# A change to a kernel

A Trainium2 kernel in Tile. Each change is traced through the code before it is run; then its result is given, and at the end why.

## The inputs

From the reference program:

~~~python
D_MODEL = 1024
BATCH = 1
SEQ = 256
DEPTH = 2
GRID_W = 64
CTX_LEN = 256
Q_BLOCK = 128
ROPE_BASE = 10000.0
NORM_EPS = 1e-6
SUBLN_EPS = 1e-5
A_HEADS = 4
A_DIM = 64
A_WIDTH = A_HEADS * 2 * A_DIM
A_COLS = 3 * A_WIDTH
B_HEADS = 4
B_NOPE = 64
B_ROPE = 32
B_VDIM = 64
B_Q_RANK = 192
B_KV_RANK = 128
B_WIDTH = B_HEADS * B_VDIM
B_COLS = B_Q_RANK + B_KV_RANK + B_ROPE
C_HEADS = 4
C_DIM = 64
C_WIDTH = C_HEADS * C_DIM
C_DECAY_LORA = 64
C_ICLR_LORA = 64
C_GATE_LORA = 128
C_GN_EPS = 64e-5
C_COLS = 3 * C_WIDTH + 2 * C_DECAY_LORA + 2 * C_ICLR_LORA + C_GATE_LORA
D_MIX = A_WIDTH + B_WIDTH + C_WIDTH
N_IN = A_COLS + B_COLS + C_COLS
IN_SPLITS = [A_COLS, A_COLS + B_COLS]
C_SPLITS = [int(s) for s in np.cumsum([C_WIDTH, C_WIDTH, C_WIDTH, C_DECAY_LORA, C_DECAY_LORA, C_ICLR_LORA, C_ICLR_LORA])]
D_FF = 256 * ((8 * D_MODEL // 3 + 255) // 256)
kernel_name = "hybrid_dit_diffattn_mla_rwkv7_block"
F32 = jnp.float32
~~~

The reference program's inputs, by name, type and shape:

~~~text
x: float32 [1, 256, 1024]
c: float32 [1, 1024]
ctx: float32 [1, 256, 1024]
c_ctx: float32 [1024]
ada_w: float32 [2, 1024, 6144]
ada_b: float32 [2, 6144]
mix_pre_g: float32 [2, 1024]
mix_post_g: float32 [2, 1024]
ffn_pre_g: float32 [2, 1024]
ffn_post_g: float32 [2, 1024]
w_in: float32 [2, 1024, 3040]
w_out: float32 [2, 1024, 1024]
lam_q1: float32 [2, 64]
lam_k1: float32 [2, 64]
lam_q2: float32 [2, 64]
lam_k2: float32 [2, 64]
a_subln_g: float32 [2, 128]
b_q_norm_g: float32 [2, 192]
b_w_q_up: float32 [2, 192, 384]
b_kv_norm_g: float32 [2, 128]
b_w_kv_up: float32 [2, 128, 512]
c_mu_prev: float32 [2, 1152]
c_mu_next: float32 [2, 1152]
c_w0: float32 [2, 2, 256]
c_w2: float32 [2, 2, 64, 256]
c_a0: float32 [2, 2, 256]
c_a2: float32 [2, 2, 64, 256]
c_g2: float32 [2, 128, 256]
c_k_k: float32 [2, 256]
c_k_a: float32 [2, 256]
c_r_k: float32 [2, 4, 64]
c_gn_g: float32 [2, 256]
c_gn_b: float32 [2, 256]
ffn_w_up: float32 [2, 1024, 5632]
ffn_conv_w: float32 [2, 3, 5632]
ffn_conv_b: float32 [2, 5632]
ffn_w_down: float32 [2, 2816, 1024]
~~~

## The kernel

This version passes the check below. Parts that the changes do not touch are left out, as marked.

~~~python
import math
from contextlib import ExitStack
import numpy as np
import concourse.bass as bass
import concourse.tile as tile
from concourse import mybir
from concourse._compat import with_exitstack
F32 = mybir.dt.float32
F32R = mybir.dt.float32r
I32 = mybir.dt.int32
AF = mybir.ActivationFunctionType
ALU = mybir.AluOpType
AX = mybir.AxisListType
PSUM = bass.MemoryType.PSUM
DRAM = bass.MemoryType.DRAM
P = 128
DM = 1024
KT = DM // P
SQ = 256
NL = 2
DFF = 2816
NFF = DFF // P
N_IN = 3040
EPS = 1e-6
SUBLN_EPS = 1e-5
GN_EPS = 64e-5
DECAY = math.exp(-0.5)
CTX, LAT = 0, 1
_PP = {}
# ... lines 30 to 37 left out
NPP = _n
_CC = {}
# ... lines 40 to 46 left out
NCC = _n
def _constants():
    c = np.zeros((P, NCC), np.float32)
    def put(name, a):
        lo, hi = _CC[name]
        c[: a.shape[0], lo:hi] = a
    p = np.arange(P)
    put("ident", np.eye(P, dtype=np.float32))
    put("ones2", (p[:, None] // 64 == p[None, :] // 64).astype(np.float32))
    put("scan", np.tile((np.arange(256) % 64 != 0).astype(np.float32), (P, 1)))
    s = (p % 64)[:, None]
    i = np.arange(64)[None, :]
    mask = np.concatenate([s < i, s <= i, s < i, s <= 63 - i], axis=1)
    put("mask", mask.astype(np.float32))
    h = ((p % 32) // 16)[:, None]
    put("par", (h == np.arange(2)[None, :]).astype(np.float32))
    rows = (np.arange(SQ) // 64).astype(np.float32)
    cols = (np.arange(SQ) % 64).astype(np.float32)
    for d, cn, sn in ((64, "cosa", "sina"), (32, "cosb", "sinb")):
        nf = d // 4
        inv = (np.float32(10000.0) ** (-np.arange(nf, dtype=np.float32) / np.float32(nf))).astype(np.float32)
        f = p % d
        axis, half, j = f // (2 * nf), (f % (2 * nf)) // nf, f % nf
        pos = np.where(axis[:, None] == 0, rows[None, :], cols[None, :])
        ang = (pos * inv[j][:, None]).astype(np.float32)
        put(cn, np.cos(ang).astype(np.float32))
        put(sn, np.sin(ang).astype(np.float32) * np.where(half == 0, -1.0, 1.0).astype(np.float32)[:, None])
    put("sel", (p[:, None] % 32 == np.arange(2)[None, :]).astype(np.float32))
    put("hsel", (p[:, None] // 64 == np.arange(2)[None, :]).astype(np.float32))
    return c
@with_exitstack
def tile_trunk(ctx: ExitStack, tc, A, out):
    nc = tc.nc
    sb = ctx.enter_context(tc.tile_pool(name="sb", bufs=1))
    psp = ctx.enter_context(tc.tile_pool(name="psp", bufs=1, space=PSUM))
    drp = ctx.enter_context(tc.tile_pool(name="drp", bufs=1, space=DRAM))
    uid = [0]
    def nm(s):
        uid[0] += 1
        return f"{s}_{uid[0]}"
    BUFS = dict(h=8, hc=4, hl=4, otc=4, otl=4, wrs=8, wrm=3, whm=3, wlm=3, wro=4, who=4, wlo=4, wra=6, wrf=3, whf=4, wlf=4, at=3, c4=14, d4=14, rk=4, xsc=1, xsd=1, xn=2, nf=4, dg=2, ar=2, gv=2, pa=6, oh=2, sh=2, ob=1, stc=2, std=2, xt=4, gt=2, qk=4, va=2, bm=3, lx=1, wx=1, vb=1, bq=3, pc=4)
    def T(tag, shape, dt=F32, pool=None):
        return sb.tile(shape, dt, tag=tag, name=nm(tag), bufs=BUFS[tag])
    PB = dict(g=2, acc=4, r=2)
    def PS(tag):
        return psp.tile([P, 512], F32, tag=tag, name=nm(tag), bufs=PB[tag])
    V, S, G, TE = nc.vector, nc.scalar, nc.gpsimd, nc.tensor
    RING = 4096 - (NCC + 2 * NPP + 16 + 256 + 1024 + 192 + 48 + 24)
    ILV = False
    PRE = 2
    TAIL_O = 4
    TAIL_F = 3
    LAG = 2
    LCH = 6
    ORD = 2
    NPER = 4096
    pers = sb.tile([P, NPER], F32, tag="pers", name="pers", bufs=1)
    poff = [0]
    def keep(n):
        poff[0] += n
        assert poff[0] <= NPER
        return pers[:, poff[0] - n : poff[0]]
    cst = keep(NCC)
    NFIRST = _CC["sel"][1]
    nc.sync.dma_start(out=cst[:, 0:NFIRST], in_=A["cst"][:, 0:NFIRST])
    def C(name):
        lo, hi = _CC[name]
        return cst[:, lo:hi]
    def after(ins, first):
        if first is not None:
            tc.add_manual_dep(
                ins.ins, first.ins.name,
                mybir.DependencyInfo(mybir.DependencyClass.Sync, mybir.DependencyReason.DATA), reason="late load",
            )
    ident = C("ident")
    pps = []
    for l in range(NL):
        pps.append(keep(NPP))
    nc.sync.dma_start(out=pps[0], in_=A["pp"][0])
    def PPc(l, name, i=None, n=None):
        lo, hi = _PP[name]
        if i is None:
            return pps[l][:, lo:hi]
        return pps[l][:, lo + i : lo + i + (n or 1)]
    x_t = [None] * 4
    x_dram = [drp.tile([P, DM], F32, tag=f"xd{i}", name=f"xd{i}") for i in range(4)]
    def load_x(j, first=False, late=None):
        x_t[j] = T("xt", [P, DM])
        if first:
            src = (A["ctx"] if j < 2 else A["x"])[0, (j % 2) * P : (j % 2 + 1) * P, :]
        else:
            src = x_dram[j]
        after(nc.sync.dma_start(out=x_t[j], in_=src), late)
    ring = keep(RING)
    rpos = [0]
    def tiny(n, dt=F32):
        if rpos[0] + n > RING:
            rpos[0] = 0
        rpos[0] += n
        return ring[:, rpos[0] - n : rpos[0]]
    def rsqrt(v, n):
        y, xh, t = tiny(n), tiny(n), tiny(n)
        V.tensor_scalar(y.bitcast(I32), v.bitcast(I32), -0.5, float(0x5F3759DF), ALU.mult, ALU.add)
        V.tensor_scalar(xh, v, -0.5, None, ALU.mult)
        for _ in range(3):
            V.tensor_tensor(t, y, xh, ALU.mult)
            V.tensor_tensor(t, t, y, ALU.mult)
            V.scalar_tensor_tensor(y, t, 1.5, y, ALU.add, ALU.mult)
        return y
    phase = ["s", None, 0]
    def split(full, tag, shape):
        h = T(tag[0], shape, F32R)
        lo = T(tag[1], shape, F32R)
        return h, lo
    def wload(src, a):
        ph = phase[0]
        raw = T("wr" + ph, [P, 1024])
        n = a * src.shape[-1]
        dma = nc.sync.dma_start(out=raw[:, :n].rearrange("p (a b) -> p a b", a=a), in_=src)
        if phase[2] < BUFS["wr" + ph]:
            after(dma, phase[1])
            phase[2] += 1
        return raw, ph
    def wgroup(src, a, b, loaded=None):
        n = a * b
        raw, ph = loaded or wload(src, a)
        h = T("wh" + ph, [P, 1024], F32R)
        lo = T("wl" + ph, [P, 1024], F32R)
        S.activation(h[:, :n], raw[:, :n], AF.Copy)
        V.tensor_tensor(lo[:, :n], raw[:, :n], h.bitcast(F32)[:, :n], ALU.subtract)
        return (
            h[:, :n].rearrange("p (a b) -> p a b", a=a),
            lo[:, :n].rearrange("p (a b) -> p a b", a=a),
        )
    def mm3(ps, lh, rh, start, stop):
        first = TE.matmul(ps, lh[0], rh[0], start=start, stop=False)
        TE.matmul(ps, lh[0], rh[1], start=False, stop=False)
        TE.matmul(ps, lh[1], rh[0], start=False, stop=stop)
        return first
    cc = keep(16).rearrange("p (k c) -> p k c", c=2)
    nc.sync.dma_start(out=cc, in_=A["cc"])
    ca = keep(256).rearrange("p (k c) -> p k c", c=32)
    G.memset(ca, 0.0)
    S.activation(ca[:, :, 0:2], cc, AF.Silu)
    gate_dram = {}
    mods = []
    for l in range(NL):
        mods.append(keep(96).rearrange("p (a b) -> p a b", b=2))
        for g in (2, 5):
            gate_dram[l, g] = drp.tile([2, DM], F32, tag=f"gate{l}{g}", name=f"gate{l}{g}")
    agate = [None, 0]
    saved_phase = [None]
    AT = dict(s="r", m="acc", f="g")
    def ada_chunk(l, ch):
        saved = list(phase)
        saved_phase[0] = phase[0]
        if phase[0] == "m":
            phase[:] = ["a"] + agate
        elif phase[0] == "f":
            phase[:] = ["a", None, 0]
        started = ada_cols(l, ch)
        if saved[0] == "m":
            agate[:] = phase[1:]
        phase[:] = saved
        return started
    def ada_cols(l, ch):
        part = ch // 2
        at = AT[saved_phase[0]]
# ... lines 215 to 226 left out
        rows, pg = rp[:, 0:512], rp[:, 512:1024]
        S.activation(rows, ps, AF.Copy)
        if part in (2, 5):
            half = ch % 2
            name = "mix_post_g" if part == 2 else "ffn_post_g"
            cs = slice(half * 512, half * 512 + 512)
            gb = T("ar", [P, DM])
# ... lines 234 to 236 left out
            TE.matmul(p2[0:2, :], C("sel"), rows, start=True, stop=True)
            V.tensor_tensor(pg[0:2, :], p2[0:2, :], gb[0:2, 0:512], ALU.add)
            V.tensor_tensor(pg[0:2, :], pg[0:2, :], gb[0:2, 512:1024], ALU.mult)
            nc.sync.dma_start(out=gate_dram[l, part][:, cs], in_=pg[0:2, :])
        else:
            p2 = PS(at)
            for j in range(4):
                TE.matmul(p2[:, 2 * j : 2 * j + 2], rows[:, j * P : (j + 1) * P], C("sel"), start=True, stop=True)
            V.tensor_tensor(mods[l][:, ch * 4 : ch * 4 + 4, :], p2[:, 0:8].rearrange("p (a b) -> p a b", b=2),
                            PPc(l, "adab", ch * 4, 4).rearrange("p (a b) -> p a b", b=1).to_broadcast((P, 4, 2)), ALU.add)
        return started
    def modulation(l, base, gname, s):
        col = 1 - s
        sc = tiny(2 * KT)
        V.scalar_tensor_tensor(
            sc[:, 0:KT], mods[l][:, (base + 1) * KT : (base + 2) * KT, col], 1.0, PPc(l, gname), ALU.add, ALU.mult
        )
        V.tensor_copy(sc[:, KT:], mods[l][:, base * KT : (base + 1) * KT, col])
        return sc
    def gate_tile(l, g, s, late):
        t = T("gt", [P, DM])
        after(nc.sync.dma_start(out=t, in_=gate_dram[l, g][1 - s].partition_broadcast(P)), late)
        return t
    def norm_stat(xt, dg):
        junk = T("xn", [P, DM])
        ss = tiny(1)
        S.activation(junk, xt, AF.Square, accum_out=ss)
        v = tiny(1)
        V.tensor_scalar(v, ss, 1.0 / DM, EPS, ALU.mult, ALU.add)
        V.tensor_scalar(dg, ident, rsqrt(v, 1), None, ALU.mult)
    def joint_h():
        hs = []
        for _ in range(KT // 2):
            h, lo = T("h", [P, 2, 512], F32R), T("h", [P, 2, 512], F32R)
            hs.append((h, lo, h.bitcast(F32)))
        return hs, [(hs[k // 2][0][:, k % 2], hs[k // 2][1][:, k % 2]) for k in range(KT)]
    def stream_h(tag):
        ts = [T(tag, [P, 4, SQ], F32R) for _ in range(KT // 2)]
        hs = [(t[:, 0:2], t[:, 2:4], t.bitcast(F32)[:, 0:2]) for t in ts]
        return hs, [(ts[k // 2][:, k % 2], ts[k // 2][:, 2 + k % 2]) for k in range(KT)]
    def norm_mod(hs, xts, dgs, sc, c0, tags):
        cs = slice(c0, c0 + SQ)
        for kp in range(KT // 2):
            ps = PS(tags[kp % len(tags)])
            full = T("nf", [P, 2, 512])
            for i in range(2):
                k = 2 * kp + i
                for j in range(2):
                    TE.matmul(ps[:, i * SQ + j * P : i * SQ + (j + 1) * P], xts[j][:, k * P : (k + 1) * P], dgs[j],
                              start=True, stop=True)
                S.activation(full[:, i, 0:SQ], ps[:, i * SQ : (i + 1) * SQ], AF.Identity,
                             bias=sc[:, KT + k : KT + k + 1], scale=sc[:, k : k + 1])
            h, lo, hf = hs[kp]
            V.tensor_copy(h[:, :, cs], full[:, :, 0:SQ])
            V.tensor_tensor(lo[:, :, cs], full[:, :, 0:SQ], hf[:, :, cs], ALU.subtract)
    def hsl(hk, lo, hi):
        return hk[0][:, lo:hi], hk[1][:, lo:hi]
    class Both:
        def __init__(self, joint=None, streams=None):
            self.joint, self.streams = joint, streams
        def tok(self, k, j):
            if self.joint:
                return hsl(self.joint[k], j * P, (j + 1) * P)
            return hsl(self.streams[j // 2][k], j % 2 * P, (j % 2 + 1) * P)
        def project(self, ps, wg, lo):
            if self.joint:
                parts = [(lo, 512, self.joint, lo)]
            else:
                parts = [(s * SQ, (s + 1) * SQ, self.streams[s], 0) for s in (CTX, LAT) if s * SQ >= lo]
            for c0, c1, hk, h0 in parts:
                for k in range(KT):
                    ins = mm3(ps[:, c0:c1], (wg[0][:, k, :], wg[1][:, k, :]), hsl(hk[k], h0, h0 + c1 - c0), k == 0, k == KT - 1)
            return ins
    def tap3(ps, o, n, wp, wc, wn, bias):
        if bias is None:
            S.activation(o[:, : n * SQ], ps[:, : n * SQ], AF.Identity, scale=wc)
        else:
            S.activation(o[:, : n * SQ], ps[:, : n * SQ], AF.Identity, scale=wc, bias=bias)
        p3 = ps[:, : n * SQ].rearrange("p (s t) -> p s t", t=SQ)
        o3 = o[:, : n * SQ].rearrange("p (s t) -> p s t", t=SQ)
        V.scalar_tensor_tensor(o3[:, :, 1:SQ], p3[:, :, 0 : SQ - 1], wp, o3[:, :, 1:SQ], ALU.mult, ALU.add)
        V.scalar_tensor_tensor(o3[:, :, 0 : SQ - 1], p3[:, :, 1:SQ], wn, o3[:, :, 0 : SQ - 1], ALU.mult, ALU.add)
    prms = [keep(24) for _ in range(NL)]
    sumsq = {(0, CTX): keep(8), (0, LAT): keep(8), (1, LAT): keep(8)}
    sbd = []
    for i in range(2):
        t = keep(512).rearrange("p (d e n) -> p d e n", d=4, e=2)
        G.memset(t, 0.0)
        sbd.append(t)
    def c_weights(l, m):
        c0 = 1888 + m * P
        return A["w_in"][l][:, c0 : c0 + P].rearrange("(k p) c -> p k c", p=P)
    def rwkv(l, lx, w2a2):
        w2, a2, g2 = w2a2[:, 0:256], w2a2[:, 256:512], lx[:, 512:768]
        after(nc.sync.dma_start(out=w2, in_=A["c_w2"][l].rearrange("d r c -> (d r) c")), phase[1])
        after(nc.sync.dma_start(out=a2, in_=A["c_a2"][l].rearrange("d r c -> (d r) c")), phase[1])
        after(nc.sync.dma_start(out=g2, in_=A["c_g2"][l]), phase[1])
        prm = prms[l]
        V.scalar_tensor_tensor(prm[:, 0:9], PPc(l, "mup"), -1.0, PPc(l, "mun"), ALU.mult, ALU.subtract)
        V.tensor_scalar(prm[:, 0:9], prm[:, 0:9], 1.0, None, ALU.add)
        V.tensor_scalar(prm[:, 9:17], pps[l][:, _PP["w0"][0] : _PP["a0"][1]], 0.5, None, ALU.mult)
        V.tensor_scalar(prm[:, 17:19], PPc(l, "ka"), 0.5, None, ALU.mult)
        V.tensor_scalar(prm[:, 19:21], PPc(l, "ka"), -0.5, 1.0, ALU.mult, ALU.add)
        wlal, kT, rT, vT = (T("rk", [P, 2, 512]) for _ in range(4))
        glT = lx[:, 0:512]
        dst = {0: rT[:, 0], 1: rT[:, 1], 2: kT[:, 0], 3: kT[:, 1], 4: vT[:, 0], 5: vT[:, 1],
               6: wlal[:, 0], 7: wlal[:, 1], 8: glT}
        def project(hk, ms, lo, hi, tag, loaded={}):
            n = hi - lo
            for m in ms:
                wg = wgroup(c_weights(l, m), KT, P, loaded.get(m))
                ps = PS(tag)
                for k in range(KT):
                    ins = mm3(ps[:, :n], (wg[0][:, k, :], wg[1][:, k, :]), hk[k], k == 0, k == KT - 1)
                tap3(ps, dst[m][:, lo:hi], n // SQ, PPc(l, "mup", m), prm[:, m : m + 1], PPc(l, "mun", m), None)
                if m == 6:
                    S.activation(wlal[:, 0, lo:hi], wlal[:, 0, lo:hi], AF.Tanh)
            return ins
        state = [None]
        def seq(s, tag, oT):
            state[0] = rwkv_seq(l, s, oT is not None, prm, w2, a2, g2, rT, kT, vT, wlal, glT, state[0], oT, tag)
        return project, seq
    chain = [None, None]
    def rwkv_seq(l, s, want, prm, w2, a2, g2, rT, kT, vT, wlal, glT, state, oT, rt):
        t0 = s * SQ
        c4 = "c4" if s == CTX else "d4"
        ts = slice(t0, t0 + SQ)
        cum = T(c4, [P, 4, SQ])
        ta = T(c4, [P, 4, SQ])
        for dsti, src, wmat, pc in ((cum, wlal[:, 0], w2, 9), (ta, wlal[:, 1], a2, 13)):
            for d in range(2):
                ps = PS(rt)
                rhs = src[d * 64 : (d + 1) * 64, ts]
                if d:
# ... lines 371 to 374 left out
                for pr in range(2):
                    pd = pr * 2 + d
                    S.activation(dsti[:, pd, :], ps[:, pr * SQ : (pr + 1) * SQ], AF.Tanh, scale=0.5,
                                 bias=prm[:, pc + pd : pc + pd + 1])
        V.tensor_scalar(cum, cum, 0.5, 0.5, ALU.mult, ALU.add)
        for pd in range(4):
            V.tensor_tensor_scan(cum[:, pd, :], C("scan"), cum[:, pd, :], 0.0, ALU.mult, ALU.add)
        Pd = T(c4, [P, 4, SQ])
        iP = T(c4, [P, 4, SQ])
        S.activation(Pd, cum, AF.Exp, scale=-DECAY)
        S.activation(iP, cum, AF.Exp, scale=DECAY)
        PC = tiny(16)
# ... lines 387 to 389 left out
        for pr in range(2):
            S.activation(ksq[:, pr, :], kT[:, pr, ts], AF.Square, scale=PPc(l, "kk", pr))
        psn = PS(rt)
        for j in range(2):
            for pr in range(2):
# ... lines 395 to 400 left out
        V.tensor_copy(rne, rn.rearrange("p (j h o) -> p j h o", j=2, o=1).to_broadcast((P, 2, 4, 64)))
        psk = PS(rt)
        for pr in range(2):
            for j in range(2):
# ... lines 405 to 408 left out
        for pr in range(2):
            V.scalar_tensor_tensor(kk[:, pr, :], kT[:, pr, ts], PPc(l, "kk", pr), psk[:, pr * SQ : (pr + 1) * SQ],
                                   ALU.mult, ALU.mult)
        AR = [T(c4, [P, 2, 4, 2, 64]) for _ in range(2)]
        BK = [T(c4, [P, 2, 4, 2, 64]) for _ in range(2)]
        kd = cum
        for pr in range(2):
            S.activation(kd[:, 2 * pr : 2 * pr + 2, :], ta[:, 2 * pr : 2 * pr + 2, :], AF.Identity,
                         scale=prm[:, 17 + pr : 18 + pr], bias=prm[:, 19 + pr : 20 + pr])
        def rev(ap, d):
            return ap[:, ::-1] if d else ap
        def rev3(ap, d):
            return ap[:, :, ::-1] if d else ap
        for d in range(2):
            V.tensor_tensor(kd[:, d::2, :], kd[:, d::2, :], rev3(kT[:, :, ts], d), ALU.mult)
            V.scalar_tensor_tensor(ta[:, d::2, :], ta[:, d::2, :], 1.0, rev3(kk, d), ALU.add, ALU.mult)
        for pr in range(2):
            p2 = slice(2 * pr, 2 * pr + 2)
# ... lines 427 to 431 left out
            for d in range(2):
                pd = 2 * pr + d
                kv = rev(kk[:, pr, :], d).rearrange("p (c i) -> p c i", i=64)
                pv = Pd[:, pd, :].rearrange("p (c i) -> p c i", i=64)
                V.tensor_tensor(AR[pr][:, d, :, 0, 1:64], kv[:, :, 1:64], pv[:, :, 0:63], ALU.mult)
                V.tensor_copy(AR[pr][:, d, :, 0, 0:1], kv[:, :, 0:1])
                if want:
                    rr = rT[:, pr, ts].rearrange("p (c i) -> p c i", i=64)
                    pw = pv
                    if d:
                        rr = rr[:, ::-1, :]
                        pw = pw[:, :, ::-1]
                    V.tensor_tensor(AR[pr][:, d, :, 1, :], rr, pw, ALU.mult)
        if want:
            m = ksq
            V.tensor_tensor(m, kd[:, 0::2, :], kd[:, 1::2, :][:, :, ::-1], ALU.add)
            pb = PS(rt)
            for pr in range(2):
                V.scalar_tensor_tensor(m[:, pr, :], rT[:, pr, ts], PPc(l, "rk", pr), m[:, pr, :], ALU.mult, ALU.mult)
                TE.matmul(pb[:, pr * SQ : (pr + 1) * SQ], C("ones2"), m[:, pr, :], start=True, stop=True)
            V.tensor_tensor(bv, pb.rearrange("p (a b) -> p a b", a=2), vT[:, :, ts], ALU.mult)
        SC = []
# ... lines 454 to 456 left out
        mask4 = C("mask").rearrange("p (r d n) -> p r d n", r=1, d=2)
        ncol = 128 if want else 64
        for c in range(4):
            sc = T(c4, [P, 4, 2, P])
            pe, po = PS(rt), PS(rt)
            for pr in range(2):
                for d in range(2):
                    cs = slice((2 * pr + d) * P, (2 * pr + d) * P + ncol)
                    ar = AR[pr][:, d, c].rearrange("p b i -> p (b i)")[:, 0:ncol]
                    bk = BK[pr][:, d, c].rearrange("p b i -> p (b i)")
                    TE.matmul(pe[:, cs], bk[0:64, :], ar[0:64, :], start=True, stop=True)
                    TE.matmul(po[0:64, cs], bk[64:128, 64:128], ar[64:128, :], start=True, stop=True)
                    TE.matmul(po[64:128, cs], bk[64:128, 0:64], ar[64:128, :], start=True, stop=True)
            for eo, ps in enumerate((pe, po)):
                V.tensor_tensor(sc[:, :, eo, 0:ncol].rearrange("p (r d) n -> p r d n", r=2),
                                ps.rearrange("p (r d n) -> p r d n", r=2, d=2)[:, :, :, 0:ncol],
                                mask4[:, :, :, 0:ncol].to_broadcast((P, 2, 2, ncol)), ALU.mult)
            for q in range(4):
                r0 = q * 32
                b0 = (q % 2) * 32
                S.activation(AB[r0 : r0 + 32, c * 4 : c * 4 + 4, :], sc[r0 : r0 + 32, :, q // 2, b0 : b0 + 32], AF.Copy)
            SC.append(sc)
        bkT = []
        for c2 in range(2):
            bt = T(c4, [P, 2, 4, 2, 64])
            pe, po = PS(rt), PS(rt)
            pe3, po3 = (x.rearrange("p (c d n) -> p c d n", c=2, d=4) for x in (pe, po))
            for ci in range(2):
                c = c2 * 2 + ci
                for pr in range(2):
                    for d in range(2):
                        pd = 2 * pr + d
                        bk = BK[pr][:, d, c].rearrange("p b i -> p (b i)")
                        TE.transpose(pe3[:, ci, pd, :], bk[0:64, :], ident[0:64, 0:64])
                        TE.transpose(po3[0:64, ci, pd, :], bk[64:128, 64:128], ident[64:128, 64:128])
                        TE.matmul(po3[64:128, ci, pd, :], bk[64:128, 0:64], ident[64:128, 64:128], start=True, stop=True)
            S.activation(bt[:, :, :, 0, :], pe3, AF.Copy)
            S.activation(bt[:, :, :, 1, :], po3, AF.Copy)
            bkT.append(bt)
        AL = T(c4, [P, 32, 32])
        t0_ins = V.transpose(AL, AB.rearrange("p (o u) t -> p t o u", o=1).to_broadcast((P, 32, 2, 16)))
        tln = T(c4, [P, 2, 512])
        TL = tln[:, 0].rearrange("p (a b) -> p a b", a=32)
# ... lines 500 to 503 left out
        for si in range(31):
# ... lines 505 to 507 left out
            V.tensor_tensor(t3, AL[:, si + 1 :, si : si + 1].to_broadcast((P, n, w)),
                            TL[:, si : si + 1, 0:w].to_broadcast((P, n, w)), ALU.mult)
            V.tensor_tensor(TL[:, si + 1 :, 0:w], TL[:, si + 1 :, 0:w], t3, ALU.add)
        Tn = tln[:, 1].rearrange("p (m h u) -> p m h u", m=16, h=2)
        V.transpose(Tn.rearrange("p m h u -> p m (h u)"), TL.rearrange("p t m -> p m t"))
        TT = T(c4, [P, 16, 64])
# ... lines 514 to 517 left out
        G.memset(TT[96:128, :, 0:32], 0.0)
        pz = PS(rt).rearrange("p (u j) -> p u j", u=16)
        for c in range(4):
            for pd in range(4):
                u = c * 4 + pd
                for eo in range(2):
                    r0 = eo * 64
                    TE.matmul(pz[r0 + 32 : r0 + 64, u, :], SC[c][r0 : r0 + 32, pd, eo, 32:64],
                              Tn[r0 : r0 + 32, :, :, u].rearrange("p m h -> p (m h)"), start=True, stop=True)
        V.tensor_copy(zs[32:64], pz[32:64])
        S.activation(zs[96:128], pz[96:128], AF.Copy)
        pt = PS(rt).rearrange("p (u j) -> p u j", u=16)
        for u in range(16):
            for eo in range(2):
                r0 = eo * 64
                TE.matmul(pt[r0 : r0 + 32, u, :], zs[r0 + 32 : r0 + 64, u, :], TT[r0 + 32 : r0 + 64, u, 32:64],
                          start=True, stop=True)
        V.tensor_copy(TT[0:32, :, 32:64], pt[0:32])
        S.activation(TT[64:96, :, 32:64], pt[64:96], AF.Copy)
        vy = T(c4, [P, 2, 2, SQ])
        vR = vy[:, 0]
        xst = T("xs" + c4[0], [P, 2, 2, 4, 64])
        V.tensor_copy(vR, vT[:, :, ts][:, :, ::-1])
        if want:
            Y = [vy[:, 1, 0], vy[:, 1, 1]]
        for c in range(4):
            sc = SC[c]
            V.tensor_copy(sc[0:64, 0:2, 0, 0:64], AR[0][0:64, :, c, 0, :])
            V.tensor_copy(sc[0:64, 2:4, 0, 0:64], AR[1][0:64, :, c, 0, :])
            V.tensor_copy(sc[64:128, 0:2, 1, 0:64], AR[0][64:128, :, c, 0, :])
            V.tensor_copy(sc[64:128, 2:4, 1, 0:64], AR[1][64:128, :, c, 0, :])
            suv = T("st" + c4[0], [P, 2, 4, 2, 64])
            SV, UV = suv[:, 0], suv[:, 1]
            pv = PS(rt).rearrange("p (d n) -> p d n", n=64)
            for pr in range(2):
                for d in range(2):
                    src = vR[:, pr, c * 64 : (c + 1) * 64] if d else vT[:, pr, t0 + c * 64 : t0 + (c + 1) * 64]
                    TE.matmul(pv[64:128, 2 * pr + d, :], src[0:64, :], ident[0:64, 0:64], start=True, stop=True)
                    TE.transpose(pv[0:64, 2 * pr + d, :], src[64:128, :], ident[64:128, 64:128])
            for W_ in (SV, UV):
                S.activation(W_[64:128, :, 0, :], pv[64:128, 0:4, :], AF.Copy)
                S.activation(W_[0:64, :, 1, :], pv[0:64, 0:4, :], AF.Copy)
            if state is None:
                after(G.memset(SV[0:64, :, 0, :], 0.0), t0_ins)
                after(G.memset(SV[64:128, :, 1, :], 0.0), t0_ins)
                zero = True
            else:
                V.tensor_copy(SV[0:64, :, 0, :], state[0:64])
                V.tensor_copy(SV[64:128, :, 1, :], state[64:128])
                zero = False
                if want:
                    SB = sbd[c % 2]
                    G.tensor_copy(SB[0:64, :, 0, :], state[0:64])
                    G.tensor_copy(SB[64:128, :, 1, :], state[64:128])
            px = PS(rt).rearrange("p (d n) -> p d n", n=64)
            for pd in range(4):
                for eo in range(2):
                    chain[s] = TE.matmul(px[eo * 64 : eo * 64 + 64, pd, :], sc[:, pd, eo, 0:64], SV[:, pd, eo, :],
                              start=True, stop=True)
            xs, st2 = xst[:, c % 2, 0], xst[:, c % 2, 1]
            V.tensor_copy(xs, px[:, 0:4, :])
            pu = PS(rt).rearrange("p (d n) -> p d n", n=64)
            for pd in range(4):
                for eo in range(2):
                    r0 = eo * 64
                    TE.matmul(pu[r0 : r0 + 64, pd, :], TT[r0 : r0 + 64, c * 4 + pd, :], xs[r0 : r0 + 64, pd, :],
                              start=True, stop=True)
            V.tensor_copy(UV[0:64, :, 0, :], pu[0:64, 0:4, :])
            S.activation(UV[64:128, :, 1, :], pu[64:128, 0:4, :], AF.Copy)
            pdl = PS(rt).rearrange("p (d n) -> p d n", n=64)
            for pd in range(4):
                for eo in range(2):
                    r0 = eo * 64
                    TE.matmul(pdl[r0 : r0 + 64, pd, :], bkT[c // 2][:, c % 2, pd, eo, :], UV[:, pd, eo, :],
                              start=True, stop=True)
            grown = pdl[:, 0:4, :]
            if not zero:
                V.tensor_tensor(st2, grown, state, ALU.add)
                grown = st2
            V.tensor_tensor(st2, grown, PC[:, c * 4 : c * 4 + 4].rearrange("p (d o) -> p d o", o=1).to_broadcast((P, 4, 64)),
                            ALU.mult)
            state = st2
            if want:
                py = PS(rt).rearrange("p (d n) -> p d n", n=64)
                for d in range(2):
                    n = 3 - c if d else c
                    r0 = 64 * (n % 2)
                    for pr in range(2):
                        pd = 2 * pr + d
                        if not zero:
                            TE.matmul(py[r0 : r0 + 64, 2 * pr : 2 * pr + 2, :], AR[pr][:, d, c, 1, :],
                                      SB[:, pd, :, :], start=True, stop=False)
                        for eo in range(2):
                            TE.matmul(py[r0 : r0 + 64, 2 * pr + eo, :], sc[:, pd, eo, 64:128], UV[:, pd, eo, :],
                                      start=zero, stop=zero or eo == 1)
                    yo = Y[n // 2][r0 : r0 + 64, :].rearrange("p (h n) -> p h n", n=64)
                    if c < 2:
                        V.tensor_copy(yo, py[r0 : r0 + 64, 0:4, :])
                    else:
                        V.tensor_tensor(yo, yo, py[r0 : r0 + 64, 0:4, :], ALU.add)
        if not want:
            return state
        pyn = PS(rt)
        for j in range(2):
            st = tiny(24)
            mv = tiny(8)
            for h in range(4):
                V.bn_stats(st[:, 6 * h : 6 * h + 6], Y[j][:, h * 64 : (h + 1) * 64])
                V.bn_aggr(mv[:, 2 * h : 2 * h + 2], st[:, 6 * h : 6 * h + 6])
            v = tiny(4)
            V.tensor_scalar(v, mv[:, 1::2], GN_EPS, None, ALU.add)
            r = rsqrt(v, 4)
            y3 = Y[j].rearrange("p (h n) -> p h n", n=64)
            V.tensor_tensor(y3, y3, mv[:, 0::2].rearrange("p (h o) -> p h o", o=1).to_broadcast((P, 4, 64)), ALU.subtract)
            V.tensor_tensor(y3, y3, r.rearrange("p (h o) -> p h o", o=1).to_broadcast((P, 4, 64)), ALU.mult)
            for pr in range(2):
                TE.transpose(pyn[:, pr * SQ + j * P : pr * SQ + (j + 1) * P], Y[j][:, pr * P : (pr + 1) * P], ident)
        fin = T(c4, [P, 4, SQ])
        sg = fin[:, 0]
        S.activation(sg, glT[:, ts], AF.Tanh, scale=0.5)
        V.tensor_scalar(sg, sg, 0.5, 0.5, ALU.mult, ALU.add)
        pg = PS(rt)
        for pr in range(2):
            TE.matmul(pg[:, pr * SQ : (pr + 1) * SQ], g2[:, pr * P : (pr + 1) * P], sg, start=True, stop=True)
        for pr in range(2):
            yc = fin[:, 1 + pr]
            S.activation(yc, pyn[:, pr * SQ : (pr + 1) * SQ], AF.Identity, scale=PPc(l, "gng", pr), bias=PPc(l, "gnb", pr))
            V.tensor_tensor(yc, yc, bv[:, pr, :], ALU.add)
            V.tensor_tensor(yc, yc, pg[:, pr * SQ : (pr + 1) * SQ], ALU.mult)
            o_split(oT, 6 + pr, 0, SQ, yc)
        return state
    def o_split(oT, k, lo, n, full):
        h, lo_, hf = oT[0][k // 2]
        k2 = k % 2
        V.tensor_copy(h[:, k2, lo : lo + n], full)
        V.tensor_tensor(lo_[:, k2, lo : lo + n], full, hf[:, k2, lo : lo + n], ALU.subtract)
    def o_split2(oT, kp, full):
        h, lo_, hf = oT[0][kp]
        V.tensor_copy(h, full)
        V.tensor_tensor(lo_, full, hf, ALU.subtract)
    SWA = [(i + 16) % 32 for i in range(32)]
    SWB = [i ^ 8 for i in range(32)]
    def rope(o, ps, rows, cos, sin, mask, scale=1.0):
        st = T("sh", [P, 4, 256])
        sh, t = st[:, 0], st[:, 1]
        V.stream_shuffle(sh[rows], ps, mask)
        if scale == 1.0:
            V.tensor_tensor(sh[rows], sh[rows], sin[rows], ALU.mult)
            V.tensor_tensor(t[rows], ps, cos[rows], ALU.mult)
        else:
            V.scalar_tensor_tensor(sh[rows], sh[rows], scale, sin[rows], ALU.mult, ALU.mult)
            V.scalar_tensor_tensor(t[rows], ps, scale, cos[rows], ALU.mult, ALU.mult)
        V.tensor_tensor(o, t[rows], sh[rows], ALU.add)
    def expsm(ps, nk, pr_, sm):
        m = tiny(1)
        V.tensor_reduce(m, ps[:, :nk], axis=AX.X, op=ALU.max, negate=True)
        S.activation(pr_[:, :nk], ps[:, :nk], AF.Exp, bias=m, accum_out=sm)
    def pv(prob, pT, nk, vtiles, rs, o, width, pvt):
        nb = nk // P
        pt = PS(pvt)
        for b in range(nb):
            TE.transpose(pt[:, b * P : (b + 1) * P], prob[:, b * P : (b + 1) * P], ident)
        S.activation(pT[:, :nk], pt[:, :nk], AF.Copy)
        po = PS(pvt)
        for b in range(nb):
            TE.matmul(po[:, :width], pT[:, b * P : (b + 1) * P], vtiles[b], start=(b == 0), stop=(b == nb - 1))
        S.activation(o, po[:, :width], AF.Copy, scale=rs)
    def qtiles(s):
        return [(0, 256, 0), (128, 256, 128)] if s == CTX else [(256, 512, 0), (384, 512, 128)]
    def mla(l, h, bm):
        wq0, wq1, wkv = bm[2][:, 0:384], bm[2][:, 384:768], bm[1][:, 512:1024]
        after(nc.sync.dma_start(out=wq0, in_=A["b_w_q_up"][l, 0:128, :]), phase[1])
        after(nc.sync.dma_start(out=wq1[0:64, :], in_=A["b_w_q_up"][l, 128:192, :]), phase[1])
        after(nc.sync.dma_start(out=wkv, in_=A["b_w_kv_up"][l]), phase[1])
        q0 = 0 if l == 0 else SQ
        pss = [PS("acc") for _ in range(4)]
        for kk in range(4):
            wg = wgroup(A["w_in"][l][kk * 256 : (kk + 1) * 256, 1536:1888].rearrange("(k p) c -> p k c", p=P), 2, 352)
            for k in range(2):
                k8 = kk * 2 + k
                for j in range(4):
                    c0 = 192 if (l and j < 2) else 0
                    mm3(pss[j][:, c0:352], h.tok(k8, j), (wg[0][:, k, c0:], wg[1][:, k, c0:]),
                        k8 == 0, k8 == 7)
# ... lines 702 to 705 left out
        for j in range(4):
            ps = pss[j]
            hasq = not (l and j < 2)
            if j % 2 == 0:
                tk2 = T("pa", [P, 2, 512])
# ... lines 711 to 716 left out
            if hasq:
                V.tensor_scalar(v[:, 0:1], ss[:, 0:1], 1.0 / 192, EPS, ALU.mult, ALU.add)
            V.tensor_scalar(v[:, 1:2], ss[:, 1:2], 1.0 / 128, EPS, ALU.mult, ALU.add)
            if hasq:
                r = rsqrt(v, 2)
                r0, r1 = r[:, 0:1], r[:, 1:2]
                V.tensor_scalar(tk[:, 0:192], ps[:, 0:192], r0, None, ALU.mult)
            else:
                r1 = rsqrt(v[:, 1:2], 1)
            V.tensor_scalar(tk[:, 192:320], ps[:, 192:320], r1, None, ALU.mult)
            V.tensor_copy(tk[:, 320:352], ps[:, 320:352])
            toks.append(tk)
            pt = PS("acc")
            if hasq:
# ... lines 731 to 740 left out
        R = slice(64, 96)
# ... lines 742 to 750 left out
    def mla_attn(l, D, oTs, tag):
        wq0, wq1, wkv, cq0, cq1, ckv, krT, vt = (D[x] for x in ("wq0", "wq1", "wkv", "cq0", "cq1", "ckv", "krT", "vt"))
        q0 = 0 if l == 0 else SQ
        R = slice(64, 96)
        cosb, sinb = C("cosb"), C("sinb")
        obt = T("ob", [P, 4, 256])
        ss = [s for s in (CTX, LAT) if oTs[s]]
        def head(h):
            ps = PS("g")
            TE.matmul(ps[0:96, q0:512], wq0[:, h * 96 : (h + 1) * 96], cq0[:, q0:512], start=True, stop=False)
            TE.matmul(ps[0:96, q0:512], wq1[0:64, h * 96 : (h + 1) * 96], cq1[0:64, q0:512], start=False, stop=True)
            qk = T("bq", [P, 2, 512])
            qT, kT_ = qk[:, 0], qk[:, 1]
            S.activation(qT[0:96, q0:512], ps[0:96, q0:512], AF.Copy)
            rope(qT[R, SQ:512], ps[R, SQ:512], R, cosb, sinb, SWB)
            pk = PS("g")
            TE.matmul(pk[0:64, :], wkv[:, h * 128 : h * 128 + 64], ckv, start=True, stop=True)
            S.activation(kT_[0:64, :], pk[0:64, :], AF.Copy)
            V.tensor_copy(kT_[R, :], krT[R, :])
            for s in ss:
                for i, (qc, nk, oc) in enumerate(qtiles(s)):
                    pa = T("pa", [P, 2, 512])
                    ps = PS("g")
# ... lines 774 to 780 left out
        def end():
            for s in ss:
                pt = PS(tag)
                for pr in range(2):
                    for i in range(2):
                        TE.transpose(pt[:, pr * SQ + i * P : pr * SQ + (i + 1) * P],
                                     obt[:, s * 2 + i, pr * P : (pr + 1) * P], ident)
                o_split2(oTs[s], 2, pt.rearrange("p (a b) -> p a b", a=2))
        return head, end
    def diff_head(l):
# ... lines 791 to 799 left out
        V.tensor_tensor(nlam, el[:, 1:2], el[:, 0:1], ALU.subtract)
        V.tensor_scalar(nlam, nlam, -lam_init, None, ALU.add)
        gsub = prms[l][:, 22:23]
        V.tensor_scalar(gsub, PPc(l, "sub"), 1.0 - lam_init, None, ALU.mult)
        return nlam, gsub
    def diff_v(l, h):
        pss = [PS("acc") for _ in range(4)]
        for kk in range(4):
            wg = wgroup(A["w_in"][l][kk * 256 : (kk + 1) * 256, 1024:1536].rearrange("(k p) c -> p k c", p=P), 2, 512)
            for k in range(2):
                k8 = kk * 2 + k
                for j in range(4):
                    mm3(pss[j], h.tok(k8, j), (wg[0][:, k, :], wg[1][:, k, :]), k8 == 0, k8 == 7)
        vt = [T("va", [P, 2, 512]) for _ in range(2)]
        for j in range(4):
            S.activation(vt[j // 2][:, j % 2], pss[j], AF.Copy)
        return vt
    def diff_qk(l, hh, h):
        cosa, sina = C("cosa"), C("sina")
        qk = T("qk", [P, 2, 512])
        for i, (c0, lo) in enumerate(((512 + h * P, 0), (h * P, 0 if l == 0 else SQ))):
            scale = 0.125 if i else 1.0
            wg = wgroup(A["w_in"][l][:, c0 : c0 + P].rearrange("(k p) c -> p k c", p=P), KT, P)
            ps = PS("g")
            agate[:] = [hh.project(ps, wg, lo), 0]
            t = qk[:, i]
            if lo == 0:
                S.activation(t[:, 0:SQ], ps[:, 0:SQ], AF.Copy, scale=scale)
            rope(t[:, SQ:512], ps[:, SQ:512], slice(0, P), cosa, sina, SWA, scale)
        return qk[:, 0], qk[:, 1]
    def diff_attn(l, vt, lam, s, oT, tag):
# ... lines 831 to 833 left out
        def head(h, kT_, qT):
            started = None
            for qi, (qc, nk, oc) in enumerate(qtiles(s)):
                pa = T("pa", [P, 2, 512])
                pr, sm = [pa[:, 0], pa[:, 1]], tiny(5)
                for i in range(2):
                    r = slice(i * 64, i * 64 + 64)
                    ps = PS("g")
                    ins = TE.matmul(ps[:, :nk], qT[r, qc : qc + P], kT_[r, :nk], start=True, stop=True)
                    started = started or ins
                    expsm(ps, nk, pr[i], sm[:, i : i + 1])
                V.reciprocal(sm[:, 2:4], sm[:, 0:2])
                cf = sm[:, 4:5]
                V.scalar_tensor_tensor(cf, sm[:, 0:1], nlam, sm[:, 3:4], ALU.mult, ALU.mult)
                V.scalar_tensor_tensor(pr[0][:, :nk], pr[1][:, :nk], cf, pr[0][:, :nk], ALU.mult, ALU.add)
                o = oh[:, h * 2 + qi]
                pv(pr[0], pr[1], nk, [vt[b // 2][:, b % 2, h * P : (h + 1) * P] for b in range(nk // P)], sm[:, 2:3], o, P, tag)
                S.activation(pr[0][:, 0:P], o, AF.Square, accum_out=ss[:, h * 2 + qi : h * 2 + qi + 1])
            return started
        def end():
            v = tiny(8)
            V.tensor_scalar(v, ss, 1.0 / P, SUBLN_EPS, ALU.mult, ALU.add)
            r = rsqrt(v, 8)
            V.tensor_tensor(oh, oh, r.rearrange("p (h o) -> p h o", o=1).to_broadcast((P, 8, P)), ALU.mult)
            for kp in range(2):
                pt = PS(tag)
                for j in range(4):
                    TE.transpose(pt[:, j * P : (j + 1) * P], oh[:, kp * 4 + j], ident)
                pa = T("pa", [P, 2, 512])
                S.activation(pa[:, 0], pt, AF.Identity, scale=gsub)
                o_split2(oT, kp, pa[:, 0].rearrange("p (a b) -> p a b", a=2))
        return head, end
    def residual(t, ssq, x):
        v = tiny(1)
        V.tensor_tensor(v, ssq[:, 0:1], ssq[:, 1:2], ALU.add)
        V.tensor_scalar(v, v, 1.0 / DM, EPS, ALU.mult, ALU.add)
        V.scalar_tensor_tensor(x, t, rsqrt(v, 1), x, ALU.mult, ALU.add)
    def finish(ps, pc, ssq, half, gate):
        cs = slice(half * 512, half * 512 + 512)
        junk = T("xn", [P, DM])
        S.activation(junk[:, 0:512], ps, AF.Square, accum_out=ssq[:, half : half + 1])
        V.tensor_tensor(pc[:, cs], ps, gate[:, cs], ALU.mult)
    def w_out(l, oT, tag, gate):
# ... lines 877 to 879 left out
        for half in range(2):
# ... lines 881 to 883 left out
            for kp in range(KT // 2):
                wg = wgroup(A["w_out"][l][kp * 256 : (kp + 1) * 256, cs].rearrange("(k p) c -> p k c", p=P), 2, 512)
                groups.extend((kp * 2 + i, wg, i) for i in range(2))
                if kp * 2 + 2 <= KT - TAIL_O:
                    for k, g_, i in groups:
                        for j in range(2):
                            ins = mm3(pss[j], hsl(oT[1][k], j * P, (j + 1) * P), (g_[0][:, i, :], g_[1][:, i, :]), k == 0, k == KT - 1)
                            started = started or ins
                    groups = []
            for j in range(2):
                for k, g_, i in groups:
                    ins = mm3(pss[j], hsl(oT[1][k], j * P, (j + 1) * P), (g_[0][:, i, :], g_[1][:, i, :]), k == 0, k == KT - 1)
                    started = started or ins
                finish(pss[j], pcs[j], ssq[j], half, gate)
        return started, pcs, ssq
    def ffn(l, hk, gate, fill):
# ... lines 900 to 903 left out
        def second(k, wg, js):
            for j, half in js:
                h, lo = acts[k]
                mm3(acc[j][half], (h[:, j * P : (j + 1) * P], lo[:, j * P : (j + 1) * P]),
                    (wg[0][:, 0, half * 512 : half * 512 + 512], wg[1][:, 0, half * 512 : half * 512 + 512]), k == 0, k == NFF - 1)
        quads = [(j, half) for j in range(2) for half in range(2)]
        def push(k):
            wg = wgroup(A["ffn_w_down"][l][k * P : (k + 1) * P, :].rearrange("(k p) c -> p k c", p=P), 1, DM)
            if k < NFF - TAIL_F:
                second(k, wg, quads)
            else:
                held.append((k, wg))
        for i in range(NFF):
            if i % 2 == 0:
# ... lines 918 to 920 left out
            g, v = gv[:, i % 2 * 2], gv[:, i % 2 * 2 + 1]
            for gi, m in enumerate((i, NFF + i)):
                wg = wgroup(A["ffn_w_up"][l][:, m * P : (m + 1) * P].rearrange("(k p) c -> p k c", p=P), KT, P)
                for k in range(KT):
                    ins = mm3(ps[:, gi * SQ : (gi + 1) * SQ], (wg[0][:, k, :], wg[1][:, k, :]), hk[k], k == 0, k == KT - 1)
                tap3(ps[:, gi * SQ : (gi + 1) * SQ], (g, v)[gi], 1, PPc(l, "cw0", m), PPc(l, "cw1", m), PPc(l, "cw2", m),
                     PPc(l, "cb", m))
            marks.append(ins)
            S.activation(g, g, AF.Silu)
            V.tensor_tensor(g, g, v, ALU.mult)
# ... lines 931 to 949 left out
    def fill(n=1):
        for _ in range(n):
            if queue:
                ada_chunk(*queue.pop(0))
    def nofill():
        pass
    def close(s, pcs, ssq, norm=True):
        dg = T("dg", [P, 8, P]) if norm else None
        for j in range(2):
            residual(pcs[j], ssq[j], x_t[2 * s + j])
            if norm:
                norm_stat(x_t[2 * s + j], dg[:, j])
        return dg
    def normed(l, s, dg, base, gname, tag, tags):
        sc = modulation(l, base, gname, s)
        hs, hk = stream_h(tag)
        norm_mod(hs, x_t[2 * s : 2 * s + 2], (dg[:, 0], dg[:, 1]), sc, 0, tags)
        return hk
# ... lines 968 to 1121 left out
_INS = ["x", "ctx", "ada_w", "ada_b", "mix_post_g", "ffn_post_g", "w_in", "w_out", "b_w_q_up", "b_w_kv_up",
# ... lines 1123 to 1126 left out
    def cols(a, n):
        return np.ascontiguousarray(np.reshape(a, (n, P)).T)
    pp = z((NL, P, NPP), np.float32)
    def put(l, name, a):
        lo, hi = _PP[name]
        pp[l, : a.shape[0], lo:hi] = a
# ... lines 1133 to 1149 left out
        lo, _ = _PP["bq"]
# ... lines 1151 to 1153 left out
        lo, _ = _PP["lam"]
# ... lines 1155 to 1165 left out
def kernel(**inputs):
# ... lines 1167 to 1170 left out
    for name, a in _arrays(inputs).items():
        arrays[f"in_{name}_dram"] = a
        aps[name] = nc.dram_tensor(f"in_{name}_dram", a.shape, F32, kind="ExternalInput").ap()
    out = nc.dram_tensor("out_0_dram", (1, SQ, DM), F32, kind="ExternalOutput").ap()
# ... lines 1175 to 1179 left out
~~~

## The check

Each version is built for the chip and then run in the instruction-level simulator with its race detector on. The run must end, and the outputs must be finite and agree with the reference within bounds. A version can fail by a data race, a semaphore race, a deadlock, NaN or inf, wrong values, a read of memory that it has not written, or a refusal by the build. The simulator fills memory that was never written with NaN and refuses most reads of bytes that still belong to an earlier tile. Tile gives a tile its slot at its first write; tiles of one tag take their slots in the order in which the code first writes them, while other ready work may be reordered; a deadlock over slots is found when the kernel is built.

## Change 1, to the kernel above

~~~diff
--- before.py
+++ after.py
@@ -91,7 +91,8 @@
     def PS(tag):
         return psp.tile([P, 512], F32, tag=tag, name=nm(tag), bufs=PB[tag])
     V, S, G, TE = nc.vector, nc.scalar, nc.gpsimd, nc.tensor
-    RING = 4096 - (NCC + 2 * NPP + 16 + 256 + 1024 + 192 + 48 + 24)
+    NPER = 4096
+    RING = NPER - (NCC + 2 * NPP + 16 + 256 + 192 + 48 + 24)
     ILV = False
     PRE = 2
     TAIL_O = 4
@@ -99,7 +100,6 @@
     LAG = 2
     LCH = 6
     ORD = 2
-    NPER = 4096
     pers = sb.tile([P, NPER], F32, tag="pers", name="pers", bufs=1)
     poff = [0]
     def keep(n):
@@ -318,11 +318,6 @@
         V.scalar_tensor_tensor(o3[:, :, 0 : SQ - 1], p3[:, :, 1:SQ], wn, o3[:, :, 0 : SQ - 1], ALU.mult, ALU.add)
     prms = [keep(24) for _ in range(NL)]
     sumsq = {(0, CTX): keep(8), (0, LAT): keep(8), (1, LAT): keep(8)}
-    sbd = []
-    for i in range(2):
-        t = keep(512).rearrange("p (d e n) -> p d e n", d=4, e=2)
-        G.memset(t, 0.0)
-        sbd.append(t)
     def c_weights(l, m):
         c0 = 1888 + m * P
         return A["w_in"][l][:, c0 : c0 + P].rearrange("(k p) c -> p k c", p=P)
@@ -565,10 +560,6 @@
                 V.tensor_copy(SV[0:64, :, 0, :], state[0:64])
                 V.tensor_copy(SV[64:128, :, 1, :], state[64:128])
                 zero = False
-                if want:
-                    SB = sbd[c % 2]
-                    G.tensor_copy(SB[0:64, :, 0, :], state[0:64])
-                    G.tensor_copy(SB[64:128, :, 1, :], state[64:128])
             px = PS(rt).rearrange("p (d n) -> p d n", n=64)
             for pd in range(4):
                 for eo in range(2):
@@ -604,12 +595,13 @@
                     r0 = 64 * (n % 2)
                     for pr in range(2):
                         pd = 2 * pr + d
-                        if not zero:
-                            TE.matmul(py[r0 : r0 + 64, 2 * pr : 2 * pr + 2, :], AR[pr][:, d, c, 1, :],
-                                      SB[:, pd, :, :], start=True, stop=False)
                         for eo in range(2):
+                            e0 = eo * 64
+                            if not zero:
+                                TE.matmul(py[r0 : r0 + 64, 2 * pr + eo, :], AR[pr][e0 : e0 + 64, d, c, 1, :],
+                                          SV[e0 : e0 + 64, pd, eo, :], start=True, stop=False)
                             TE.matmul(py[r0 : r0 + 64, 2 * pr + eo, :], sc[:, pd, eo, 64:128], UV[:, pd, eo, :],
-                                      start=zero, stop=zero or eo == 1)
+                                      start=zero, stop=True)
                     yo = Y[n // 2][r0 : r0 + 64, :].rearrange("p (h n) -> p h n", n=64)
                     if c < 2:
                         V.tensor_copy(yo, py[r0 : r0 + 64, 0:4, :])
~~~

### Trace

Step 1. The hunks in order.
- Hunk 1 moves `NPER = 4096` above `RING` and drops 1024 from the subtracted sum, so the `tiny` ring inside `pers` grows by 1024 columns.
- Hunk 2 deletes the old `NPER` line.
- Hunk 3 deletes `sbd`: two `keep(512)` areas and their two GpSimd memsets.
- Hunk 4 deletes `SB = sbd[c % 2]` and two `G.tensor_copy` from `state`.
- Hunk 5 replaces one K=128, N=128 matmul per (d, pr) by two K=64, N=64 matmuls, one per `eo`. They read `AR[pr][e0:e0+64, d, c, 1, :]` and `SV[e0:e0+64, pd, eo, :]` and write `py`. The `stop` flags change too.

Step 2. Space in `pers`. The `keep` calls are NCC, 2·NPP, RING, 16, 256, 2·96 = 192, 2·24 = 48 and 3·8 = 24. With RING = 4096 − (NCC + 2·NPP + 16 + 256 + 192 + 48 + 24), the sum is exactly 4096. Before the change the same sum had 1024 for `sbd` and was also exactly 4096. The assertion `poff[0] <= NPER` holds, and the tile `[P, NPER]` has the same bytes. `NPER` is bound before `RING` and before `pers`.

Step 3. Could the longer ring spoil a `tiny` value? The test `if rpos[0] + n > RING: rpos[0] = 0` now wraps 1024 columns later, so each value lives through more later allocations, not fewer. A read of a never-written ring cell could have been hidden by an earlier lap. In the printed users, `y`, `xh`, `ss`, `v`, `sc`, `sm`, `st` and `mv` are written over every column that is read: `sc[:, 0:KT]` and `sc[:, KT:]` both, `sm` columns 0:2, 2:4 and 4, `mv` by four `bn_aggr` of two columns. The allocations in mla and mla_attn are partly left out, so they stay unjudged.

Step 4. Who writes the new right operand? `SV = suv[:, 0]` has shape [P, 4, 2, 64]. For a non-None state, `V.tensor_copy(SV[0:64, :, 0, :], state[0:64])` fills rows 0..63 of e=0, and `V.tensor_copy(SV[64:128, :, 1, :], state[64:128])` fills rows 64..127 of e=1. The read `SV[e0:e0+64, pd, eo, :]` takes rows 0..63, e=0 for eo=0 and rows 64..127, e=1 for eo=1. Those are exactly the state bytes. The two other quarters hold V data from `for W_ in (SV, UV)`, and the slices avoid them.

Step 5. Is the product equal? Old: all 128 rows of `AR` against `SB[:, pd]`, with state on the diagonal blocks and zeros elsewhere from the memset. Column block e of the result is therefore AR rows 64e..64e+63 transposed times state rows 64e..64e+63. New: the same 64-row contraction into `2 * pr + eo`. For pr=1, d=0, eo=1, pd is 2 and the target is block 3; the old N=128 output began at block 2 and put e=1 in block 3. Shapes are lhsT [64, 64], rhs [64, 64], out [64, 64]. They agree.

Step 6. Is anything overwritten between the `SV` writes and the late read? `UV` is `suv[:, 1]`, so its later copies touch the other half. The next chunk takes another slot of `stc` or `std` (2 slots). For c=2 the tile must wait for chunk 0's readers. In LAT the readers of chunk 0 now include the new matmuls, but the accumulating matmuls of the same `py` already read `UV` in that tile at the same place in the program. The release point is practically unchanged, and no wait cycle is added.

Step 7. Chunk trips. First CTX chunk: `state is None`, zero is True, the new matmul is skipped, and each `sc` matmul has start=True, stop=True, as before. Chunk 1: zero is False; per eo, AR with start=True, stop=False, then sc with start=False, stop=True. Chunk 3 does likewise. LAT chunk 0 receives the CTX state, so zero is False and `SV` is copied first. With `want` False the whole block is absent.

Step 8. The written bits. `py` is one bank: [P, 8, 64] fp32 = 2 KiB. For c=1, d=0: n=1, r0=64; d=1: n=2, r0=0. The two directions always sit in different quadrant pairs, since c and 3−c differ in parity. Within one direction the order is start block 0, add block 0, start block 1, add block 1, start block 2, and so on. The Trainium skill's PSUM page says a start clears the bits, not the data, over the bank and the written quadrants. The start for block 1 clears block 0's bits only after block 0's addition, and nothing is added to block 0 again. Data survive.

Step 9. Could the start for block 1 be issued before the addition to block 0? It needs only `AR` and `SV`, while that addition waits for `UV`, so it is ready earlier. If hoisted, block 0's addition would overwrite. However, dependencies are kept at bank level within a PSUM tensor, and two TensorE instructions in one bank retain queue order. All these writes share the `py` tile, so source order holds. Matmuls on this engine also start and complete in program order.

Step 10. Row tiles. eo=0 uses array rows 0..63 and eo=1 uses rows 64..127, both into the same bank and quadrants. The skill's PSUM page warns that writes from different row tiles of one mode into one bank and quadrant can collide. Here the K=128 `sc` matmul stands between any two K=64 ones: AR0, sc0, AR1, sc1, AR0 for the next pr. It uses every row group, so it shares array rows with both neighbours, and two distinct half-row tiles are never adjacent in this bank. The earlier neighbour `pdl` uses another bank.

Step 11. Operand rules. Starts are partition 0 or 64 on both inputs and 0 or 64 on output, all legal tile positions. Both inputs are fp32 in SBUF and the output is 64 fp32 columns of one bank.

Step 12. Removed GpSimd work. The two copies only read `state` and wrote `sbd`. Every new reader depends on the VectorE copies into `SV`, which Tile tracks by access. The memsets of `SV` tied to `t0_ins` remain. No printed line names `sbd` or `SB` any more.

Step 13. Weighing. No fault follows from the printed lines. The riskiest new access is the start=True matmul for eo=1 into a bank whose eo=0 block is just finished, from the other row half. The intervening `sc[:, pd, eo, 64:128]` matmul over all 128 rows, with bank order on TensorE, closes it. The forecast is that the version passes; what risk remains lies in the row-tile handling and the unseen ring users.

Verdict before the run: it passes the check (chance of passing: 89 in 100).

### Result

The version failed with a data race.

~~~text
PsumBankConflict: PSUM bank conflict (core 0): PE WRITE(r_194_1429) and the earlier PE WRITE(r_194_1429) both use PSUM bank 1, partitions 64-95, and nothing orders them: the earlier instruction is PE instruction #864 and engine PE is only synchronized with PE instructions through #852. PSUM collision: two Tensor Engine matmuls from different row tiles (stationary operands at SBUF partitions 0 and 64, tiling mode 64x64) write the same PSUM bank quadrant (partitions 64-127 and 64-127) without ordering. The PE array runs different row tiles of one tiling mode concurrently; on trn2 this is NRT error 1004 (PSUM_COLLISION) at 4 or more fp32 columns per matmul and silently wrong sums at 1-2 columns.
Prior Instruction I-1430 :  PE Matmult out=[dt.float32@r_194_1429_set+32768:[[512, 64], [1, 64]]] in=[dt.float32@stc_189_1381_set:[[1024, 64], [1, 64]], dt.float32@c4_152_992_set+192:[[1024, 64], [1, 64]]] start_tensor_calc=True stop_tensor_calc=False tile_size=(64, 64) tile_position=(0, 64) 
Current Instruction I-1432 :  PE Matmult out=[dt.float32@r_194_1429_set+32832:[[512, 64], [1, 64]]] in=[dt.float32@stc_189_1381_set+65600:[[1024, 64], [1, 64]], dt.float32@c4_152_992_set+65728:[[1024, 64], [1, 64]]] start_tensor_calc=True stop_tensor_calc=False tile_size=(64, 64) tile_position=(64, 64) 
~~~

## Trying a fix

The message names I-1430 and I-1432, both start=True writes into tile `r_194_1429`, bank 1, partitions 64-127. Their positions are (0, 64) and (64, 64) in mode 64x64. The offsets decode as `c` = 1, `d` = 0, `pr` = 0: block 0 from rows 0..63, block 1 from rows 64..127. PE is synchronized only through #852, before #864. The new `e0` slices of `AR` and `SV` made these row tiles; the old matmul contracted all 128 rows. Step 10 relied on the `sc` matmul between them, but the check accepts no such order, and Tile gives only queue order. A repair must keep one row half per bank. Two PSUM tiles, indexed by `eo`, do that without restoring `sbd`. Other printed half-row matmuls already separate their halves by tile or quadrant.

~~~diff
--- before.py
+++ after.py
@@ -590,5 +590,5 @@
             state = st2
             if want:
-                py = PS(rt).rearrange("p (d n) -> p d n", n=64)
+                py = [PS(rt).rearrange("p (d n) -> p d n", n=64) for _ in range(2)]
                 for d in range(2):
                     n = 3 - c if d else c
@@ -599,13 +599,15 @@
                             e0 = eo * 64
                             if not zero:
-                                TE.matmul(py[r0 : r0 + 64, 2 * pr + eo, :], AR[pr][e0 : e0 + 64, d, c, 1, :],
+                                TE.matmul(py[eo][r0 : r0 + 64, pr, :], AR[pr][e0 : e0 + 64, d, c, 1, :],
                                           SV[e0 : e0 + 64, pd, eo, :], start=True, stop=False)
-                            TE.matmul(py[r0 : r0 + 64, 2 * pr + eo, :], sc[:, pd, eo, 64:128], UV[:, pd, eo, :],
+                            TE.matmul(py[eo][r0 : r0 + 64, pr, :], sc[:, pd, eo, 64:128], UV[:, pd, eo, :],
                                       start=zero, stop=True)
                     yo = Y[n // 2][r0 : r0 + 64, :].rearrange("p (h n) -> p h n", n=64)
-                    if c < 2:
-                        V.tensor_copy(yo, py[r0 : r0 + 64, 0:4, :])
-                    else:
-                        V.tensor_tensor(yo, yo, py[r0 : r0 + 64, 0:4, :], ALU.add)
+                    for eo in range(2):
+                        ye, pe = yo[:, eo::2, :], py[eo][r0 : r0 + 64, 0:2, :]
+                        if c < 2:
+                            V.tensor_copy(ye, pe)
+                        else:
+                            V.tensor_tensor(ye, ye, pe, ALU.add)
         if not want:
             return state
~~~

Each bank now receives half-row writes from one row half only, plus full-row `sc` writes of another tiling mode. The `eo::2` views put block `pr` back at head `2 * pr + eo`. The new risk is slots: both `py` tiles are live together, and tag `r` has two. The `pe`/`po` pairs already need two, and `pu` and `pdl` have readers placed before the `py` writes, so no wait cycle is expected. Left-out users of `tiny` remain a small risk. Chance of passing: 88 in 100.

The patched version passed the check.

The pass confirms that the half-row products may sit in separate PSUM tiles and that two live `py` tiles fit; it was not run on a chip. The patch cures the fault and keeps the whole change. "Each bank now receives half-row writes from one row half only" holds for the `py` tiles; `pu` still sends both halves into one bank, in different quadrants. So "A repair must keep one row half per bank" is too strict: different quadrants of one bank, or a real wait between the two halves, would also meet the rule. Given up: with two slots of tag `r`, the next chunk's `pv` must wait for readers of `py[0]`. No other printed place needs mending.

## Why change 1 failed

The rule comes from the message and from the Trainium skill's PSUM page: matmuls from different row tiles of one tiling mode must not write one bank and quadrant at the same time, and software must order them. Before the change, the full-height contraction against the block-diagonal `SB` left no half-row tiles in `py`.

On a chip, such writes at 64 columns raise error 1004 when they overlap. Whether the full-height matmul between them prevents overlap was not run.

The trace in hindsight. Step 10 reached the right pair and the right rule, then closed it with "two distinct half-row tiles are never adjacent in this bank". That an interposed K=128 matmul orders its neighbours was assumed, while the PSUM page asks for software synchronization. Step 9's "retain queue order" settles the written bits but not collisions, since row tiles are precisely the case where queue order is not enough. Step 13 repeated the closure.

The printed kernel showed its own discipline. `pe` and `po` are separate tiles for rows 0 and 64; `pv` and `pu` send the two row halves to different output partitions. The patched version follows the first of these patterns. The arithmetic of steps 2, 5 and 7 holds.

To carry over. When a K=128 matmul is split into row halves, check that the halves write different PSUM banks or different quadrants, or that a semaphore wait or an explicit drain orders them. Do not count queue order, or a full-height matmul between them, as the synchronization.
